# A change to a kernel

A Trainium2 kernel in raw Bass. Each change is traced through the code before it is run; then its result is given, and at the end why.

## The inputs

From the reference program:

~~~python
D_MODEL = 2048
BATCH = 1
SEQ = 256
DEPTH = 2
CHUNK = 64
RET_WIDTH = D_MODEL // 2
RET_HEADS = 4
RET_HEAD_DIM = RET_WIDTH // RET_HEADS
ROPE_BASE = 10000.0
RET_GN_EPS = 1e-5
RWKV_WIDTH = D_MODEL - RET_WIDTH
RWKV_HEAD_DIM = 64
RWKV_HEADS = RWKV_WIDTH // RWKV_HEAD_DIM
RWKV_LN_EPS = 64e-5
DECAY_RANK = _rwkv_lora_rank(1.8, 0.5)
ICLR_RANK = _rwkv_lora_rank(1.8, 0.5)
VRES_RANK = _rwkv_lora_rank(1.3, 0.5)
GATE_RANK = _rwkv_lora_rank(0.6, 0.8)
RET_IN = 4 * RET_WIDTH
RWKV_IN = 3 * RWKV_WIDTH + DECAY_RANK + ICLR_RANK + GATE_RANK
EVEN_IN = RET_IN + RWKV_IN
LRU_WIDTH = D_MODEL
LRU_BLOCK = 256
LRU_BLOCKS = LRU_WIDTH // LRU_BLOCK
CONV_WIDTH = 4
LRU_C = 8.0
D_FF = 4 * D_MODEL
NORM_EPS = 1e-6
N_EVEN = (DEPTH + 1) // 2
N_ODD = DEPTH // 2
kernel_name = 'hybrid_retention_rwkv7_rglru_trunk'
~~~

The reference program's inputs, by name, type and shape:

~~~text
x: float32 [1, 256, 2048]
ev_norm: float32 [1, 2048]
ev_w_in: float32 [1, 2048, 7456]
ev_w_out: float32 [1, 2048, 2048]
rw_mu: float32 [1, 3360]
rw_w0: float32 [1, 1024]
rw_w2: float32 [1, 64, 1024]
rw_a0: float32 [1, 1024]
rw_a2: float32 [1, 64, 1024]
rw_g2: float32 [1, 160, 1024]
rw_k_k: float32 [1, 1024]
rw_k_a: float32 [1, 1024]
rw_r_k: float32 [1, 16, 64]
rw_lnx_w: float32 [1, 1024]
rw_lnx_b: float32 [1, 1024]
rw_v0: float32 [0, 1024]
rw_v1: float32 [0, 1024, 32]
rw_v2: float32 [0, 32, 1024]
od_norm: float32 [1, 2048]
od_w_in: float32 [1, 2048, 4096]
od_conv_w: float32 [1, 4, 2048]
od_conv_b: float32 [1, 2048]
od_gx_w: float32 [1, 8, 256, 256]
od_gx_b: float32 [1, 2048]
od_ga_w: float32 [1, 8, 256, 256]
od_ga_b: float32 [1, 2048]
od_lam: float32 [1, 2048]
od_w_out: float32 [1, 2048, 2048]
ff_norm: float32 [2, 2048]
ff_w1: float32 [2, 2048, 8192]
ff_w2: float32 [2, 8192, 2048]
final_norm: float32 [2048]
~~~

## The kernel

This version passes the check below. Parts that the changes do not touch are left out, as marked.

~~~python
from contextlib import ExitStack
import concourse.bass as bass
from concourse import mybir
ALU = mybir.AluOpType
ACT = mybir.ActivationFunctionType
AX_X = mybir.AxisListType.X
F32 = mybir.dt.float32
F32R = mybir.dt.float32r
P = 128
T = 256
HALVES = T // P
D = 2048
KT = D // P
WIDE = 512
# ... lines 15 to 42 left out
def trunk(nc, x_in, params, consts, cossin, rdecay, ev_w_in, ev_w_out, rw_w2, rw_a2, rw_g2, od_w_in, gx_w, ga_w,
          od_w_out, ff_w1, ff_w2, final_norm, out):
    ctx = ExitStack()
    with ctx:
# ... lines 47 to 49 left out
        def sem(name):
            if name not in sems:
                sems[name] = ctx.enter_context(nc.semaphore(name))
            return sems[name]
# ... lines 54 to 69 left out
        x = lasting("x", [P, HALVES, D])
# ... lines 71 to 77 left out
        ssq = lasting("ssq", [P, 4, HALVES])
        rstd = lasting("rstd", [P, HALVES])
        lam = lasting("lam", [P, 6, KT])
        stg = lasting("stg", [P, 2, HALVES, WIDE])
        junk = lasting("junk", [P, WIDE])
# ... lines 83 to 90 left out
        ret_tok = early("ret_tok", [P, 8, HALVES, WIDE])
# ... lines 92 to 110 left out
        table_d = rt("table_d", [P, RET_HEADS, HALVES, T])
        scores = rt("scores", [P, 2, HALVES, T])
        rstat, rmean, rdev = (rw("rstat", [P, HALVES, 6]), rw("rmean", [P, RET_HEADS, HALVES, 2]),
                              rw("rdev", [P, RET_HEADS, HALVES]))
# ... lines 115 to 133 left out
        hi_ready, lo_ready, unit_used = sem("hi_ready"), sem("lo_ready"), sem("unit_used")
        t_done = [sem("t_done0"), sem("t_done1")]
        x_landed = [sem(f"x_landed{k}") for k in range(4)]
        x_updated, ssq_done = sem("x_updated"), sem("ssq_done")
# ... lines 138 to 140 left out
        def wait_count(eng, s, value):
            if not isinstance(value, int) or value > 0:
                eng.wait_ge(s, value)
# ... lines 144 to 147 left out
        def split_hi(act, n, j, wide=WIDE):
            act.wait_ge(raw_landed[j % RING], 16 * (2 * n + j // RING + 1))
            wait_count(act, unit_used, 8 * n + j - RING + 1)
            act.activation(w_hi[:, j % RING, :, 0:wide], raw[:, j % RING, :, 0:wide], ACT.Copy).then_inc(hi_ready, 1)
        def split_lo(dve, n, j, wide=WIDE):
            dve.wait_ge(hi_ready, 8 * n + j + 1)
            dve.tensor_tensor(w_lo[:, j % RING, :, 0:wide], raw[:, j % RING, :, 0:wide],
                              w_hi[:, j % RING, :, 0:wide], ALU.subtract).then_inc(lo_ready, 1)
        def multiply_part(pe, n, part, lhs, bank, wide=WIDE):
# ... lines 157 to 167 left out
        def multiply_unit(pe, n, j, lhs, bank, wide=WIDE):
            for part in range(4 * j, 4 * j + 4):
                multiply_part(pe, n, part, lhs, bank, wide)
        def sp_group(sp, g, w, row0, col0, side=None):
            for j in range(UNITS):
                row = row0 + (D // 2 if j < UNITS // 2 else -(D // 2)) if g.get("swap") else row0
                load_unit(sp, g["n"], j, w, row, col0, g["wide"])
                if side:
                    side("sp", sp, j)
        def pe_group(pe, g, lhs, prev=None, side=None):
            if g["free"]:
                pe.wait_ge(*g["free"])
            for j in range(UNITS):
                if j == 2 and prev:
                    pe_post(pe, prev)
                if callable(g["need"]):
                    g["need"](pe, j)
                elif g["need"] is not None and j in (0, 6):
                    pe.wait_ge(lhs_ready, g["need"][j // 6])
                multiply_unit(pe, g["n"], j, lhs, g["bank"], g["wide"])
                if side:
                    side("pe", pe, j)
        def act_group(act, g, prev=None, side=None):
            for j in range(UNITS):
                split_hi(act, g["n"], j, g["wide"])
                if j == 2 and prev:
                    act_evacuate(act, prev)
                if j == 5 and prev:
                    act_after_transpose(act, prev)
                if side:
                    side("act", act, j)
        def dve_group(dve, g, prev=None, side=None):
            for j in range(UNITS):
                split_lo(dve, g["n"], j, g["wide"])
                if j == 2 and prev:
                    dve_evacuate(dve, prev)
                if j == 5 and prev:
                    dve_after_transpose(dve, prev)
                if j == 7 and prev:
                    dve_finish_norm(dve, prev)
                if side:
                    side("dve", dve, j)
        def act_evacuate(act, g):
            if g["post"] in ("square", "z"):
                act.wait_ge(unit_used, 8 * (g["n"] + 1))
                act.wait_ge(rstd_ready, g["norm"])
                wait_count(act, t_done[g["bank"]], g["tused"])
                for h in range(HALVES):
                    last = act.activation(stg[:, g["bank"], h, 0:g["wide"]], acc[2 * g["bank"] + h][:, 0:g["wide"]],
                                          g.get("func", ACT.Relu if g["post"] == "square" else ACT.Copy),
                                          scale=rstd[:, h:h + 1])
                    last.then_inc(stg_written, 1)
        def pool_square(pool, g):
            pool.wait_ge(stg_written, 2 * g["stg"] + 2)
            s = stg[:, g["bank"], :, :]
            pool.tensor_tensor(s, s, s, ALU.mult).then_inc(squared, 1)
        def pe_post(pe, g):
            b = g["bank"]
            if g["post"] == "x":
                if not g["transposed"]:
                    return
                if g.get("loaded"):
                    pe.wait_ge(x_landed[g["col"] // WIDE], 16)
                else:
                    pe.wait_ge(x_updated, g["xu"] + 1)
                src = lambda h, c: x[:, h, g["col"] + c * P:g["col"] + (c + 1) * P]
            else:
                if g["post"] == "square":
                    pe.wait_ge(squared, g["hid"] + 1)
                else:
                    pe.wait_ge(stg_written, 2 * g["stg"] + 2)
                src = lambda h, c: stg[:, b, h, c * P:min((c + 1) * P, g["wide"])]
            if g["tp"]:
                pe.wait_ge(*g["tp"])
            for c in range(-(-g["wide"] // P)):
                for h in range(HALVES):
                    s = src(h, c)
# ... lines 245 to 267 stand in the diff
            if g["post"] == "square":
                act.wait_ge(t_done[b], g["tused"] + 1)
                for c in range(2):
                    t = (hidA_hi if g["g"] < 2 else hidB_hi)[:, (4 * g["g"] + 2 * c) % 8:(4 * g["g"] + 2 * c) % 8 + 2, :]
                    act.activation(t, tp[2 * b + c][:, :].rearrange("p (c t) -> p c t", c=2), ACT.Copy).then_inc(t_hi, 1)
        def dve_evacuate(dve, g):
            if g["post"] == "x" and not g.get("loaded"):
                dve.wait_ge(unit_used, 8 * (g["n"] + 1))
                for h in range(HALVES):
                    xs = x[:, h, g["col"]:g["col"] + WIDE]
                    last = dve.tensor_tensor(xs, acc[2 * g["bank"] + h][:, :], xs, ALU.add)
                last.then_inc(x_updated, 1)
        def dve_after_transpose(dve, g):
            b = g["bank"]
            if g["post"] == "x":
                if g["transposed"]:
                    for c in range(4):
                        kt = g["col"] // P + c
                        dve.wait_ge(t_hi, g["thi"] + 2 * (c // 2) + 2)
                        last = dve.scalar_tensor_tensor(xT_lo[:, kt, :], tp[2 * b + c // 2][:, (c % 2) * T:(c % 2 + 1) * T],
                                                        pcol(g["gain"], kt), xT_hi[:, kt, :], ALU.mult, ALU.subtract)
                        last.then_inc(lhs_ready, 1)
                if g["col"] == 3 * WIDE and g.get("summed", True):
                    dve.wait_ge(ssq_done, HALVES * (g["xs"] + 1))
                    dve.tensor_reduce(rstd[:, :], ssq[:, :, :].rearrange("p g h -> p h g"), AX_X, ALU.add).then_inc(var_ready, 1)
                    dve.wait_ge(var_ready, 2 * g["norm"] - 1)
                    dve.tensor_scalar(rstd[:, :], rstd[:, :], 1.0 / D, NORM_EPS, ALU.mult, ALU.add).then_inc(var_ready, 1)
            if g["post"] == "square":
                for c in range(2):
                    k = (4 * g["g"] + 2 * c) % 8
                    a, l = (hidA_hi, hidA_lo) if g["g"] < 2 else (hidB_hi, hidB_lo)
                    dve.wait_ge(t_hi, g["thi"] + c + 1)
                    dve.tensor_tensor(l[:, k:k + 2, :], tp[2 * b + c][:, :].rearrange("p (c t) -> p c t", c=2),
                                      a[:, k:k + 2, :], ALU.subtract).then_inc(lhs_ready, 1)
            if g["post"] == "z":
                for c in range(-(-g["wide"] // (2 * P))):
                    dve.wait_ge(t_done[b], g["tused"] + 1)
                    g["move"](dve, c, tp[2 * b + c]).then_inc(z_ready, 1)
        def dve_finish_norm(dve, g):
            if g["post"] == "x" and g["col"] == 3 * WIDE and g.get("summed", True):
                dve.wait_ge(std_ready, g["norm"])
                dve.reciprocal(rstd[:, :], rstd[:, :]).then_inc(rstd_ready, 1)
        def step(role, eng, g, w, row0, col0, lhs, prev, side=None):
            if role == "sp":
                sp_group(eng, g, w, row0, col0, side)
            elif role == "pe":
                pe_group(eng, g, lhs, prev, side)
            elif role == "act":
                act_group(eng, g, prev, side)
            elif role == "dve":
                dve_group(eng, g, prev, side)
            elif prev and prev["post"] == "square":
                pool_square(eng, prev)
        def finish(role, eng, prev):
            if role == "pe":
                pe_post(eng, prev)
            elif role == "act":
                act_evacuate(eng, prev)
                act_after_transpose(eng, prev)
            elif role == "dve":
                dve_evacuate(eng, prev)
                dve_after_transpose(eng, prev)
                dve_finish_norm(eng, prev)
            elif role == "pool" and prev["post"] == "square":
                pool_square(eng, prev)
        def load_posts(gain):
            return [dict(post="x", loaded=True, transposed=True, gain=gain, col=k * WIDE, bank=k % 2, wide=WIDE,
                         tused=k // 2, tp=(lhs_ready, 4 * (k - 1)) if k > 1 else None, xu=0, xs=k, thi=4 * k,
                         lhs=4 * k, norm=1) for k in range(4)]
        def residual(c, k, gain, q=0, last=True):
            return dict(n=c["n"] + k, bank=k % 2, post="x", col=k * WIDE, transposed=last and gain is not None, gain=gain,
                        summed=last, wide=WIDE, tused=c["tused"][k % 2] + k // 2, xu=c["xu"] + k, xs=c["xs"] + k,
                        thi=c["thi"] + 4 * k, lhs=c["lhs"] + 4 * k, tp=(lhs_ready, c["lhs"] + 4 * max(k - 1, 0)),
                        norm=c["norm"] + 1)
        def mlp_group(c, q, g, gain):
            n, lhs0 = c["n"] + 8 * q, c["lhs"] + 8 * q
            if g < 4:
                free = (x_updated, c["xu"] + 4 * (q - 1) + g + 3) if g < 2 else (stg_written, 2 * (c["stg"] + 4 * q + g - 1))
                return dict(n=n + g, bank=g % 2, post="square", g=g, wide=WIDE, free=free, need=(c["lhs"] - 4, c["lhs"]),
# ... lines 347 to 350 left out
            at = dict(n=n + 4, tused=[t + 2 * q + 2 for t in c["tused"]], xu=c["xu"] + 4 * q, xs=c["xs"], thi=c["thi"] + 8 * q + 8,
                      lhs=lhs0 + 8, norm=c["norm"])
            r = residual(at, k, gain, last=last)
            r["free"] = (stg_written, 2 * (c["stg"] + 4 * q + g - 1)) if k < 2 else (x_updated, at["xu"] + k - 1)
# ... lines 355 to 371 left out
        def after_mlp(c, gain):
            t = 4 if gain else 0
            return dict(n=c["n"] + 32, tused=[v + 8 + t // 2 for v in c["tused"]], stg=c["stg"] + 16, hid=c["hid"] + 16,
                        xu=c["xu"] + 16, xs=c["xs"] + 4, thi=c["thi"] + 32 + 4 * t, lhs=c["lhs"] + 32 + 4 * t,
# ... lines 376 to 380 left out
        rho_t, em_t = junk[:, 0:T], junk[:, T:2 * T]
# ... lines 382 to 386 left out
        LORA = dict(n=0, bank=0, post="z", wide=LORA_W, free=None, need=(12, 16), tused=2, stg=0, norm=1,
                    tp=(lhs_ready, 16), move=lora_move)
        def rkv(i, odd):
# ... lines 390 to 392 left out
            return dict(n=1 + v, bank=1 - odd, post="z", wide=WIDE, need=None, stg=1 + v, norm=1, move=move,
# ... lines 394 to 396 left out
        RET_N, RET_STG = 7, 7
        def once(eng, name, count):
            eng.wait_ge(sem(name), count)
# ... lines 400 to 414 left out
        def over_chunks(col, wide=P):
            return con[:, col:col + wide].rearrange("p (o n) -> p o n", o=1).broadcast_to((P, NCHUNK, wide))
# ... lines 417 to 483 left out
        def dve_front_sum(dve, q, bank=acc[0]):
            dve.wait_ge(sem("kk_sum_done"), q + 1)
            dve.tensor_scalar(nrm_t, bank[:, 0:T], 1e-24, None, ALU.max).then_inc(sem("kk_sum_read"), 1)
# ... lines 487 to 506 left out
        def act_front_square(act, q):
            act.wait_ge(sem("mixed"), 3 * q + 3)
            act.activation(b_t, z_at(q, K_BLOCK), ACT.Square, scale=pcol_at("k_k", q)).then_inc(sem("kk_square"), 1)
        def act_front_tanh(act, q, bank=acc[1]):
# ... lines 511 to 519 left out
        def act_front_root(act, q):
            act.wait_ge(sem("kk_sum_read"), q + 1)
# ... lines 522 to 528 left out
        def pe_front_lora(pe, q, bank=acc[1]):
# ... lines 530 to 534 left out
        def pe_front_sum(pe, q, bank=acc[0]):
# ... lines 536 to 538 left out
            mm(bank[:, 0:T], ones, b_t).then_inc(sem("kk_sum_done"), 1)
        def pe_mean(pe, n, bank=acc[0]):
# ... lines 541 to 543 left out
        def pe_variance(pe, n, bank=acc[0]):
# ... lines 545 to 549 left out
        def dve_centre(dve, n, bank=acc[0]):
            dve.wait_ge(sem("mean_done"), n + 1)
            dve.scalar_tensor_tensor(cen_t, bank[:, 0:T], -1.0 / CHUNK, out_t, ALU.mult, ALU.add).then_inc(sem("centred"), 1)
        def act_centre_square(act, n):
            act.wait_ge(sem("centred"), n + 1)
            act.activation(csq_t, cen_t, ACT.Square).then_inc(sem("centred_square"), 1)
        def dve_variance(dve, n, bank=acc[0]):
# ... lines 557 to 570 left out
        def dve_gate(dve, own, n, bank=acc[0]):
# ... lines 572 to 599 left out
        def rwkv_dve(dve, p, norm, front):
            g, q = RET_N + p, p + 1
# ... lines 602 to 623 left out
            split_lo(dve, g, 2)
            split_lo(dve, g, 3)
            for l in range(1, LEVELS):
# ... lines 627 to 633 left out
                if l == 2:
                    split_lo(dve, g, 4)
# ... lines 636 to 643 left out
                if l == 4:
                    split_lo(dve, g, 5)
# ... lines 646 to 652 left out
            split_lo(dve, g, 6)
            if norm:
                dve_result_lo(dve, p - 1)
            for c in range(NCHUNK - 1):
# ... lines 657 to 669 left out
                if c == 0:
                    split_lo(dve, g, 7)
                if c == 1 and front:
                    dve_front_kk(dve, front_own, q)
            if front:
                dve.wait_ge(sem("inv_t_done"), LEVELS * (p + 1))
                dve_front_keys(dve, q)
                split_lo(dve, g + 1, 0)
# ... lines 678 to 681 left out
                split_lo(dve, g + 1, 1)
            own.end()
        def rwkv_act(act, p, norm, front):
            g, q = RET_N + p, p + 1
# ... lines 686 to 689 left out
            split_hi(act, g, 2)
            split_hi(act, g, 3)
# ... lines 692 to 699 left out
            for l in range(LEVELS):
# ... lines 701 to 705 left out
                if l == 1:
                    split_hi(act, g, 4)
                    if front:
                        act_front_tanh(act, q)
                if l == 2:
                    split_hi(act, g, 5)
                if l == 3:
                    if norm:
                        act_result_hi(act, p - 1)
                    split_hi(act, g, 6)
# ... lines 716 to 718 left out
            for c in range(NCHUNK):
# ... lines 720 to 723 left out
                if c == 0:
                    split_hi(act, g, 7)
                    if front:
                        act_front_root(act, q)
                if front:
# ... lines 729 to 731 left out
                    if c == 2:
                        split_hi(act, g + 1, 0)
# ... lines 734 to 736 left out
            for h in range(HALVES):
                act.activation(ret_tok[:, bass.ds(p, 1), h, :].rearrange("p o n -> p (o n)"), acc[2 + h][:, :], ACT.Copy,
                               scale=rstd[:, h:h + 1]).then_inc(stg_written, 1)
            if front:
                split_hi(act, g + 1, 1)
        def more(pe, p, parts, m):
            due = min(32, parts[0] + m)
            for part in range(parts[1], due):
                multiply_part(pe, RET_N + p, part, xT, 1)
            parts[:] = due, max(due, parts[1])
        def rwkv_pe(pe, p, norm, front, parts):
# ... lines 748 to 766 left out
            last.then_inc(sem("tokens_done"), 1)
            if norm:
                pe_variance(pe, p - 1)
            more(pe, p, parts, 2)
            pe.wait_ge(sem("seen_ready"), 3 * p + 3)
            for c in range(NCHUNK):
                last = nc.tensor.transpose(tp[3][:, c * P:(c + 1) * P], beta_bd[:, c, :], ident)
            last.then_inc(sem("tokens_done"), 1)
            more(pe, p, parts, 2)
            pe.wait_ge(sem("inv_start"), p + 1)
            for c in range(NCHUNK):
                last = nc.tensor.transpose(tp[1][:, c * P:(c + 1) * P], key_bd[:, c, :], ident)
            last.then_inc(sem("inv_t_done"), 1)
            if front:
                pe_front_lora(pe, p + 1)
            pe.wait_ge(sem("tokens_ready"), 3 * p + 2)
            for l in range(1, LEVELS):
                more(pe, p, parts, 1)
                pe.wait_ge(sem("level_ready"), 5 * p + l)
                pe.wait_ge(sem("inv_t_ready"), LEVELS * p + l)
                for c in range(NCHUNK):
                    last = mm(tp[2][:, c * P:(c + 1) * P], level_a[:, c, :], inv_t[:, c, :])
                last.then_inc(sem("y_done"), 1)
                more(pe, p, parts, 2)
                pe.wait_ge(sem("w_ready"), 5 * p + l)
                if l > 1:
                    pe.wait_ge(sem("inv_ready"), 4 * p + l - 1)
                for c in range(NCHUNK):
                    last = mm(tp[1][:, c * P:(c + 1) * P], key_bd[:, c, :], beta_bd[:, c, :])
                last.then_inc(sem("inv_t_done"), 1)
                if l < LEVELS - 1:
                    for c in range(NCHUNK):
                        last = mm(tp[0][:, c * P:(c + 1) * P], beta_bd[:, c, :], key_bd[:, c, :])
                    last.then_inc(sem("inv_done"), 1)
                if l == 3 and front:
                    pe_front_sum(pe, p + 1)
            pe.wait_ge(sem("tokens_ready"), 3 * p + 3)
            for c in range(NCHUNK):
                s, v = state[:, c % 2, :], v_tok[:, c, :]
                if c:
                    pe.wait_ge(sem("state_ready"), 3 * p + c)
                    mm(tp[2][:, 0:P], kappa_bd[:, c, :], s, last=False)
                mm(tp[2][:, 0:P], seen_v[:, c, :], v, first=(c == 0)).then_inc(sem("rhs_done"), 1)
                if c == 0:
                    if front:
                        pe.wait_ge(sem("kk_sum_read"), p + 2)
                    else:
                        pe.wait_ge(sem("gated"), p)
                    mm(acc[0][:, 0:T], ones, sq_t).then_inc(sem("bonus_done"), 1)
                more(pe, p, parts, 1)
                if c == 0:
                    pe.wait_ge(sem("inv_t_ready"), LEVELS * (p + 1))
                pe.wait_ge(sem("rhs_ready"), NCHUNK * p + c + 1)
                mm(tp[3][:, 0:P], inv_t[:, c, :], rhs_u[:, :]).then_inc(sem("u_done"), 1)
                more(pe, p, parts, 1)
                pe.wait_ge(sem("u_ready"), NCHUNK * p + c + 1)
                if c < NCHUNK - 1:
                    mm(tp[0][:, 0:P], key_tok[:, c, :], v, last=False)
                    mm(tp[0][:, 0:P], beta_tok[:, c, :], u_bd[:, :], first=False).then_inc(sem("state_done"), 1)
                y = tp[1][:, c * CHUNK:(c + 1) * CHUNK]
                if c:
                    mm(y, s, chunks(rho_t)[:, c, :], last=False)
                mm(y, v, seen_y[:, 1, c, :], first=(c == 0), last=False)
                last = mm(y, u_bd[:, :], seen_y[:, 0, c, :], first=False)
            last.then_inc(sem("out_done"), 1)
            more(pe, p, parts, 32)
        def first_front(role, eng, j):
            if role == "dve":
                if j == 0:
                    once(eng, "masks_landed", 16)
                    rwkv_prepare_dve(eng)
                if j == 5:
# ... lines 839 to 844 stand in the diff
                    dve_front_key(eng, own, 0)
                    dve_front_kk(eng, own, 0)
            elif role == "act":
                if j == 3:
                    rwkv_prepare_act(eng)
                if j == 6:
# ... lines 851 to 856 stand in the diff
            elif role == "pe":
                if j == 6:
                    once(eng, "masks_landed", 16)
                    once(eng, "lora_inputs", 4)
                    eng.wait_ge(stg_written, 12)
                    pe_front_sum(eng, 0, acc[2])
                    pe_front_lora(eng, 0, acc[3])
        def even_in(role, eng, prev, parts):
            step(role, eng, LORA, ev_w_in, 0, RET_IN + 3 * RET_W, xT, prev)
            if role == "sp":
                eng.dma_start(con[:, P:], consts[:, P:]).then_inc(sem("masks_landed"), 16)
            step(role, eng, rkv(0, 0), ev_w_in, 0, RET_IN, xT, LORA)
            with eng.Fori(0, 2) as i:
# ... lines 870 to 881 stand in the diff
            if role == "pe":
                more(eng, 0, parts, 4)
        def rwkv(role, eng, parts):
            LAST = RW_BLOCKS - 1
            if role == "sp":
                with eng.Fori(0, RW_BLOCKS) as p:
                    for j in range(UNITS):
                        load_unit(eng, RET_N + p, j, ev_w_in, 0, p * WIDE)
            elif role == "pool":
                once(eng, "rw_zeroed", 11)
                once(eng, "masks_landed", 16)
                load_front_lora(eng, 0)
                load_gate_lora(eng, 0)
                once(eng, "lora_done", 1)
                load_front_lora(eng, 1)
                rwkv_pool(eng, 0, False, True)
                with eng.Fori(1, 4) as p:
                    rwkv_pool(eng, p, True, True)
                load_cos_sin(eng)
                for p in range(4, RW_BLOCKS):
                    rwkv_pool(eng, p, True, p < LAST - 1, turns=2 * (p - 4))
            elif role == "dve":
                once(eng, "z_ready", 14)
                dve_front_keys(eng, 0)
                dve_front_kappa(eng, 0)
                dve_front_rho(eng, 0)
                rwkv_dve(eng, 0, False, True)
                with eng.Fori(1, LAST) as p:
                    rwkv_dve(eng, p, True, True)
                rwkv_dve(eng, LAST, True, False)
            elif role == "act":
                rwkv_act(eng, 0, False, True)
                with eng.Fori(1, LAST) as p:
                    rwkv_act(eng, p, True, True)
                rwkv_act(eng, LAST, True, False)
            elif role == "pe":
                parts[0] = 0
                once(eng, "z_ready", 14)
                rwkv_pe(eng, 0, False, True, parts)
                with eng.Fori(1, LAST) as p:
                    rwkv_pe(eng, p, True, True, [0, 0])
                rwkv_pe(eng, LAST, True, False, [0, 0])
        def ret_view(kind, h, half=None, part=None):
            group, c0 = 2 * kind + h // 2, (h % 2) * 2 * P + (part or 0) * P
            c1 = c0 + (2 * P if part is None else P)
            return ret_tok[:, group, :, c0:c1] if half is None else ret_tok[:, group, half, c0:c1]
        ret_cos, ret_sin = z[:, V_BLOCK:V_BLOCK + 2, 0:P], z[:, V_BLOCK:V_BLOCK + 2, P:2 * P]
        rot_a, rot_b = (z[:, V_BLOCK + i, :].rearrange("p (h n) -> p h n", h=HALVES) for i in (2, 3))
        def load_cos_sin(pool):
            once(pool, "bonus_ready", 2)
            pool.dma_start(z[:, V_BLOCK:V_BLOCK + 2, :], cossin.rearrange("(h p) a c -> p h (a c)", p=P))\
                .then_inc(sem("cs_landed"), 16)
        def rotate_step(pool, item, i):
            t1, t2 = (ret_view(item % 2, item // 2, part=part) for part in range(2))
            products, rotated = sem("rotation_products"), sem("rotated")
            if item == 0 and i == 0:
                once(pool, "bonus_ready", 4)
                once(pool, "stg_written", 2 * (RET_STG + 4))
                once(pool, "cs_landed", 16)
            if i == 0 and item:
                pool.wait_ge(rotated, 2 * item)
            if i in (2, 3):
                pool.wait_ge(products, 4 * item + i - 1)
            if i == 4:
                pool.wait_ge(products, 4 * item + 4)
            out, a, b, op = ((rot_a, t1, ret_sin, ALU.mult), (rot_b, t2, ret_sin, ALU.mult), (t1, t1, ret_cos, ALU.mult),
                             (t2, t2, ret_cos, ALU.mult), (t1, t1, rot_b, ALU.subtract), (t2, t2, rot_a, ALU.add))[i]
            pool.tensor_tensor(out, a, b, op).then_inc(products if i < 4 else rotated, 1)
        RET_DONE = 2 * (RET_STG + 8)
        LAST = RW_BLOCKS - 1
        QK_BANKS = ((2, 3), (0, 1), (2, 3), (0, 1))
        OUT_BANKS = (tp[2], tp[3], tp[0], tp[1])
# ... lines 954 to 957 left out
        def retention(role, eng, g, w):
# ... lines 959 to 961 left out
            elif role == "pool":
# ... lines 963 to 970 left out
            elif role == "dve":
                def mask(h):
# ... lines 973 to 976 left out
                    eng.tensor_tensor(scores[:, h % 2, :, :], SCORE_BANKS[h][:, :].rearrange("p (m n) -> p m n", m=HALVES),
                                      table_d[:, h, :, :], ALU.mult).then_inc(sem("scores_ready"), 1)
                def stats(h):
                    once(eng, "ret_out_done", h + 1)
                    for i in range(HALVES):
                        eng.bn_stats(rstat[:, i, :], OUT_BANKS[h][:, i * T:(i + 1) * T]).then_inc(sem("ret_stats"), 1)
                    once(eng, "ret_stats", 4 * h + 2)
                    for i in range(HALVES):
# ... lines 985 to 989 left out
                def norm(a):
# ... lines 991 to 993 left out
                    for h in (2 * a, 2 * a + 1):
                        for i in range(HALVES):
# ... lines 996 to 999 left out
                for j in range(2):
                    split_lo(eng, n, j)
                mask(0)
                dve_variance(eng, LAST, acc[2])
                split_lo(eng, n, 2)
# ... lines 1005 to 1008 left out
                split_lo(eng, n, 3)
# ... lines 1010 to 1015 left out
                split_lo(eng, n, 4)
# ... lines 1017 to 1019 left out
                split_lo(eng, n, 5)
                norm(1)
                split_lo(eng, n, 6)
# ... lines 1023 to 1026 left out
                split_lo(eng, n, 7)
            elif role == "act":
# ... lines 1029 to 1037 left out
                split_hi(eng, n, 0)
                split_hi(eng, n, 1)
# ... lines 1040 to 1042 left out
                split_hi(eng, n, 2)
                split_hi(eng, n, 3)
# ... lines 1045 to 1048 left out
                split_hi(eng, n, 4)
                for a in range(2):
# ... lines 1051 to 1053 left out
                    split_hi(eng, n, 5 + a)
# ... lines 1055 to 1058 left out
                split_hi(eng, n, 7)
            elif role == "pe":
                def turn(bank, view, name):
                    for part in range(2):
                        for half in range(HALVES):
# ... lines 1064 to 1070 left out
                def score(h):
                    once(eng, "qk_ready", 2 * h + 2)
                    for m in range(HALVES):
# ... lines 1074 to 1077 left out
                def weigh(h):
                    once(eng, "scores_ready", h + 1)
                    for i in range(HALVES):
# ... lines 1081 to 1119 left out
                weigh(3)
                project(16)
                for h in range(RET_HEADS):
                    once(eng, "y_gated", h + 1)
                    turn(Y_BANKS[h], lambda half, part: y_ret(h, half)[:, part * P:(part + 1) * P], "y_turned")
                for j in range(4, UNITS):
                    once(eng, "ret_split", j - 3)
                    multiply_unit(eng, n, j, mixed, 0)
        C_EVEN_OUT = dict(n=15, tused=(6, 5), xu=0, xs=4, thi=16, lhs=16, norm=1)
        def mixed(kt):
            return hid((kt + KT // 2) % KT)
        def even_out_group(k):
            return dict(residual(C_EVEN_OUT, k, "ff_norm0"), swap=True, need=None,
                        free=None if k < 2 else (x_updated, C_EVEN_OUT["xu"] + k - 1))
        def even_projection(role, eng):
            retention(role, eng, even_out_group(0), ev_w_out)
            for k in range(1, 4):
                step(role, eng, even_out_group(k), ev_w_out, 0, k * WIDE, mixed, even_out_group(k - 1))
            return even_out_group(3)
        def out_projection(role, eng, c, w, gain, free, tp_first, need, prev=None, side=None):
            def g(k):
                r = residual(c, k, gain)
                r["free"] = free(k) if k < 2 else (x_updated, c["xu"] + k - 1)
                r["need"] = need if k == 0 else None
                if k < 2 and tp_first:
                    r["tp"] = tp_first
                return r
            for k in range(4):
                step(role, eng, g(k), w, 0, k * WIDE, hid, prev, side if k == 0 else None)
                prev = g(k)
            return prev
        C_MLP0 = dict(n=19, tused=(8, 7), stg=15, hid=0, xu=4, xs=8, thi=32, lhs=32, norm=2)
        C_ODD = after_mlp(C_MLP0, "od_norm")
        ODD_STG, ODD_Z = C_ODD["stg"], 14
        def branch(v):
            k = v % 4
            def move(dve, c, bank):
                return dve.tensor_copy(x_raw[:, 4 * k + 2 * c:4 * k + 2 * c + 2, CONV - 1:],
                                       bank[:, :].rearrange("p (c t) -> p c t", c=2))
            if v < 2:
                free, tp_free = (x_updated, C_ODD["xu"] - 1 + v), (lhs_ready, C_ODD["lhs"])
            else:
                free, tp_free = (stg_written, 2 * (ODD_STG + v - 1)), (z_ready, ODD_Z + 2 * (v - 1))
            if 3 <= v <= 6:
                tp_free = (sem("gates_read"), 8 * (v - 2))
            if 4 <= v <= 7:
                free = (sem("gates_read"), 8 * (v - 3))
            return dict(n=C_ODD["n"] + v, bank=v % 2, post="z", wide=WIDE, free=free, tp=tp_free, move=move,
                        need=(C_ODD["lhs"] - 4, C_ODD["lhs"]) if v == 0 else None, stg=ODD_STG + v, norm=C_ODD["norm"],
                        tused=C_ODD["tused"][v % 2] + v // 2, func=ACT.Gelu_apprx_tanh if v >= 4 else ACT.Copy)
        def branch_step(role, eng, v, prev):
            step(role, eng, branch(v), od_w_in, 0, (D if v < 4 else 0) + (v % 4) * WIDE, xT, prev,
                 odd_side(v) if v >= 2 else None)
        def prepare_lambda(role, eng):
            src = par[:, COLS["lam"][0]:COLS["lam"][0] + KT]
            a, e, zz, z2, q, out8 = (lam[:, i, :] for i in range(6))
            if role == "dve":
                own = Own(eng, "lambda_own")
                own(eng.tensor_scalar(zz, src, -1.0, None, ALU.mult))
                own(eng.tensor_tensor(a, src, zz, ALU.max))
                own(eng.tensor_scalar(out8, zz, 0.0, None, ALU.max))
                once(eng, "lambda_exp", 1)
                own(eng.tensor_scalar(q, e, 2.0, None, ALU.add))
                own(eng.reciprocal(q, q))
                own(eng.tensor_tensor(zz, e, q, ALU.mult))
                own(eng.tensor_tensor(z2, zz, zz, ALU.mult))
                own(eng.tensor_scalar(q, z2, 1.0 / 15, None, ALU.mult))
                for odd in (13, 11, 9, 7, 5, 3):
                    own(eng.scalar_tensor_tensor(q, q, 1.0 / odd, z2, ALU.add, ALU.mult))
                own(eng.scalar_tensor_tensor(q, q, 1.0, zz, ALU.add, ALU.mult))
                own(eng.scalar_tensor_tensor(out8, q, 2.0, out8, ALU.mult, ALU.add))
                eng.tensor_scalar(out8, out8, -LRU_C, None, ALU.mult).then_inc(sem("lambda_ready"), 1)
# ... lines 1192 to 1198 stand in the diff
            for i in taps:
                j = CONV - 1 - i
                for b in (2 * n, 2 * n + 1):
                    view, tap = x_raw[:, b, j:j + T], par[:, COLS["conv_w"][0] + KT * j + b:COLS["conv_w"][0] + KT * j + b + 1]
                    if i == 0:
                        ins = dve.tensor_scalar(conv[:, b, :], view, tap, pcol("conv_b", b), ALU.mult, ALU.add)
                    else:
                        ins = dve.scalar_tensor_tensor(conv[:, b, :], view, tap, conv[:, b, :], ALU.mult, ALU.add)
                    ins.then_inc(sem("conv_step"), 1)
                once(dve, "conv_step", 8 * n + 2 * i + 2)
        def odd_gate_banks(v, n):
            b = v % 2
            return (tp[2 * b], tp[2 * b + 1]) if n % 2 == 0 else (acc[2 - 2 * b], acc[3 - 2 * b])
        def odd_gates_pe(pe, v, n):
            once(pe, "conv_step", 8 * n + 8)
            once(pe, f"gate_w_landed{n % 2}", 32 * (n // 2 + 1))
            if n % 2 == 0:
                once(pe, "z_ready", ODD_Z + 2 * (v - 1))
            else:
                once(pe, "stg_written", 2 * (ODD_STG + v))
            for i in range(2):
                for jh in range(2):
                    for ih in range(2):
                        last = nc.tensor.matmul(odd_gate_banks(v, n)[i][:, jh * T:(jh + 1) * T],
                                                gate_w[:, n % 2, i, ih, jh * P:(jh + 1) * P],
                                                conv[:, 2 * n + ih, :], start=(ih == 0), stop=(ih == 1))
            last.then_inc(sem("gates_done"), 1)
        def odd_gates_act(act, v, n):
            once(act, "gates_done", n + 1)
            for i, (t, bias) in enumerate(((gate_x, "gx_b"), (gate_a, "ga_b"))):
                for jh in range(2):
                    act.activation(t[:, 2 * n + jh, :], odd_gate_banks(v, n)[i][:, jh * T:(jh + 1) * T], ACT.Sigmoid,
                                   bias=pcol(bias, 2 * n + jh)).then_inc(sem("gates_read"), 1)
        def load_gate_w(sp, n):
            if n >= 2:
                once(sp, "gates_done", n - 1)
            for i, w in enumerate((gx_w, ga_w)):
                sp.dma_start(gate_w[:, n % 2, i, :, :], w[n].rearrange("(i p) j -> p i j", p=P))\
                   .then_inc(sem(f"gate_w_landed{n % 2}"), 16)
        def odd_product(role, eng, k):
            a, c = ((hidA_hi, hidA_lo) if k < 2 else (hidB_hi, hidB_lo)), 4 * (k % 2)
            if role == "pool":
                once(eng, "scanned", k + 1)
                once(eng, "z_ready", ODD_Z + 8 + 2 * (k + 1))
                eng.tensor_tensor(quad(gate_t, k), quad(gate_t, k), x_raw[:, 4 * k:4 * k + 4, CONV - 1:], ALU.mult)\
                   .then_inc(sem("odd_mixed"), 1)
            elif role == "act":
                once(eng, *(("root_in", k + 3) if k < 2 else ("scanned", k + 1)))
                once(eng, "odd_mixed", k + 1)
                eng.activation(a[0][:, c:c + 4, :], quad(gate_t, k), ACT.Copy).then_inc(sem("odd_hi"), 1)
            elif role == "dve":
                once(eng, "odd_hi", k + 1)
# ... lines 1251 to 1256 stand in the diff
                    act.activation(t[:, kt, :], gate_a[:, kt, :], func, scale=lam[:, 5, kt:kt + 1]).then_inc(sem(name), 1)
        def odd_roots(act, k):
            once(act, "root_in", k + 1)
            act.activation(quad(gate_t, k), quad(gate_t, k), ACT.Sqrt, scale=-1.0).then_inc(sem("roots_ready"), 1)
        def odd_root_input(dve, k):
            once(dve, "squares_ready", k + 1)
            dve.scalar_tensor_tensor(quad(gate_t, k), quad(gate_a, k), 1.0, quad(gate_t, k), ALU.add, ALU.mult)\
               .then_inc(sem("root_in"), 1)
            dve.memset(quad(conv, k)[:, :, 0:1], 0.0).then_inc(sem("restarts_set"), 1)
        def odd_scan(dve, k):
            once(dve, "inputs_ready", k + 1)
            once(dve, "restarts_set", k + 1)
            flat = lambda t: quad(t, k).rearrange("p c t -> p (c t)")
            dve.tensor_tensor_scan(flat(gate_t), flat(conv), flat(gate_x), 0.0, ALU.mult, ALU.add).then_inc(sem("scanned"), 1)
        def odd_pool(pool):
            def bx(k):
                once(pool, "gates_read", 8 * (k + 1))
                pool.tensor_tensor(quad(gate_x, k), quad(gate_x, k), quad(conv, k), ALU.mult).then_inc(sem("bx_ready"), 1)
            for k in range(4):
                bx(k)
                once(pool, "decays_ready", 4 * k + 4)
                once(pool, "tangents_ready", 4 * k + 4)
                pool.tensor_tensor(quad(gate_a, k), quad(conv, k), quad(conv, k), ALU.mult).then_inc(sem("squares_ready"), 1)
                once(pool, "roots_ready", k + 1)
                pool.tensor_tensor(quad(gate_x, k), quad(gate_x, k), quad(gate_t, k), ALU.mult).then_inc(sem("inputs_ready"), 1)
                if k == 3:
                    odd_product("pool", pool, 0)
                    odd_product("pool", pool, 1)
            for k in (2, 3):
                odd_product("pool", pool, k)
        def odd_side(v):
            def side(role, eng, j):
                if role == "dve":
                    if v == 2 and j == 0:
                        eng.memset(x_raw[:, :, 0:CONV - 1], 0.0).then_inc(sem("odd_zeroed"), 1)
                        once(eng, "odd_zeroed", 1)
                    if v <= 5 and j in (0, 1, 3, 4):
                        once(eng, "z_ready", ODD_Z + 2 * (v - 1))
                        odd_conv(eng, 2 * (v - 2) + j // 3, (0, 1) if j % 3 == 0 else (2, 3))
                    if 4 <= v <= 7 and j == 6 - (v == 7):
                        odd_root_input(eng, v - 4)
                    if 5 <= v <= 7 and j == 2:
                        odd_scan(eng, v - 5)
                    if v == 7 and j == 7:
                        odd_scan(eng, 3)
                    if v == 8 and j in (0, 1, 3, 6):
                        odd_product("dve", eng, (0, 1, 3, 6).index(j))
                elif role == "act":
                    if 3 <= v <= 6 and j == 7:
                        for n in (2 * (v - 3), 2 * (v - 3) + 1):
                            odd_gates_act(eng, v, n)
                    if 4 <= v <= 7 and j == 3:
                        odd_decays(eng, v - 4)
                    if 5 <= v <= 7 and j == 0:
                        odd_roots(eng, v - 5)
                    if v == 7 and j == 6:
                        odd_roots(eng, 3)
                    if v == 7 and j == 7:
                        odd_product("act", eng, 0)
                    if v == 8 and j in (0, 1, 6):
                        odd_product("act", eng, (0, 1, 6).index(j) + 1)
                elif role == "pe":
                    if 3 <= v <= 6 and j in (1, 4):
                        odd_gates_pe(eng, v, 2 * (v - 3) + j // 4)
                elif role == "sp":
                    if v == 2 and j in (0, 1):
                        load_gate_w(eng, j)
                    if 3 <= v <= 5 and j == 6 or 4 <= v <= 6 and j == 1:
                        load_gate_w(eng, 2 * (v - 2) if j == 6 else 2 * (v - 3) + 1)
            return side
        C_ODD_OUT = dict(C_ODD, n=C_ODD["n"] + 8, tused=[t + 4 for t in C_ODD["tused"]])
        C_MLP1 = dict(n=C_ODD["n"] + 12, tused=[t + 6 for t in C_ODD["tused"]], stg=C_ODD["stg"] + 8, hid=C_ODD["hid"],
                      xu=C_ODD["xu"] + 4, xs=C_ODD["xs"] + 4, thi=C_ODD["thi"] + 16, lhs=C_ODD["lhs"] + 16,
# ... lines 1330 to 1358 left out
        def _(sp):
            sp.dma_start(ident, consts[:, CIDENT:CIDENT + P]).then_inc(tables_landed, 16)
            for k in range(4):
                sp.dma_start(x[:, :, k * WIDE:(k + 1) * WIDE],
                             x_in[:, k * WIDE:(k + 1) * WIDE].rearrange("(h p) n -> p h n", p=P)).then_inc(x_landed[k], 16)
# ... lines 1364 to 1370 left out
            for k in range(4):
                for h in range(HALVES):
                    sp.wait_ge(out_ready, HALVES * k + h + 1)
                    sp.dma_start(out[h * P:(h + 1) * P, k * WIDE:(k + 1) * WIDE],
                                 x[:, h, k * WIDE:(k + 1) * WIDE]).then_inc(out_stored, 16)
            sp.wait_ge(out_stored, 16 * 4 * HALVES)
# ... lines 1377 to 1385 left out
        def _(dve):
# ... lines 1387 to 1392 left out
            for k in range(4):
                for h in range(HALVES):
                    xs = x[:, h, k * WIDE:(k + 1) * WIDE]
                    dve.scalar_tensor_tensor(xs, xs, rstd[:, h:h + 1], gain_row[:, k * WIDE:(k + 1) * WIDE],
# ... lines 1397 to 1425 left out
def kernel(**inputs):
# ... lines 1427 to 1434 left out
    table = dict(mu=a["rw_mu"], w0=a["rw_w0"], a0=a["rw_a0"], k_k=a["rw_k_k"], k_a=a["rw_k_a"], r_k=a["rw_r_k"],
# ... lines 1436 to 1453 left out
~~~

## The check

Each version is built for the chip and then run in the instruction-level simulator with its race detector on. The run must end, and the outputs must be finite and agree with the reference within bounds. A version can fail by a data race, a semaphore race, a deadlock, NaN or inf, wrong values, a read of memory that it has not written, or a refusal by the build. The simulator fills memory that was never written with NaN and refuses most reads of bytes that still belong to an earlier tile.

## Change 1, to the kernel above

~~~diff
--- before.py
+++ after.py
@@ -245,23 +245,29 @@
                     last = nc.tensor.transpose(tp[2 * b + c // 2][0:s.shape[1], (c % 2) * T + h * P:(c % 2) * T + (h + 1) * P],
                                                s, ident)
             last.then_inc(t_done[b], 1)
+        def act_squares(act, g, col):
+            for h in range(HALVES):
+                if g.get("loaded"):
+                    act.wait_ge(x_landed[col // WIDE], 16)
+                else:
+                    act.wait_ge(x_updated, g["xu"] + 1)
+                wait_count(act, ssq_done, HALVES * g["xs"] + h)
+                act.activation(junk[:, :], x[:, h, col:col + WIDE], ACT.Square,
+                               accum_out=ssq[:, col // WIDE, h:h + 1]).then_inc(ssq_done, 1)
         def act_after_transpose(act, g):
             b = g["bank"]
             if g["post"] == "x" and g.get("summed", True):
-                for h in range(HALVES):
-                    if g.get("loaded"):
-                        act.wait_ge(x_landed[g["col"] // WIDE], 16)
-                    else:
-                        act.wait_ge(x_updated, g["xu"] + 1)
-                    wait_count(act, ssq_done, HALVES * g["xs"] + h)
-                    act.activation(junk[:, :], x[:, h, g["col"]:g["col"] + WIDE], ACT.Square,
-                                   accum_out=ssq[:, g["col"] // WIDE, h:h + 1]).then_inc(ssq_done, 1)
+                if not g.get("loaded"):
+                    act_squares(act, g, g["col"])
                 if g["transposed"]:
                     act.wait_ge(t_done[b], g["tused"] + 1)
                     for c in range(4):
                         kt = g["col"] // P + c
                         act.activation(xT_hi[:, kt, :], tp[2 * b + c // 2][:, (c % 2) * T:(c % 2 + 1) * T], ACT.Copy,
                                        scale=pcol(g["gain"], kt)).then_inc(t_hi, 1)
+                if g.get("loaded") and g["col"] == 3 * WIDE:
+                    for k in range(4):
+                        act_squares(act, dict(g, xs=g["xs"] - 3 + k), k * WIDE)
                 if g["col"] == 3 * WIDE and g.get("summed", True):
                     act.wait_ge(var_ready, 2 * g["norm"])
                     act.activation(rstd[:, :], rstd[:, :], ACT.Sqrt).then_inc(std_ready, 1)
@@ -839,6 +845,7 @@
                     once(eng, "z_ready", 12)
                     dve_front_mix(eng, 0)
                 if j == 7:
+                    split_lo(eng, RET_N, 0)
                     own = Own(eng, "front_own", 0, 7)
                     dve_front_sum(eng, 0, acc[2])
                     dve_front_decay(eng, own, 0)
@@ -851,6 +858,7 @@
                     act_front_square(eng, 0)
                     act_front_v(eng, 0)
                 if j == 7:
+                    split_hi(eng, RET_N, 0)
                     act_front_tanh(eng, 0, acc[3])
                     act_front_exp(eng, 0)
                     act_front_root(eng, 0)
@@ -870,12 +878,11 @@
                 step(role, eng, rkv(i, 1), ev_w_in, 0, RET_IN + (2 * i + 1) * WIDE, xT, rkv(i, 0))
                 step(role, eng, rkv(i + 1, 0), ev_w_in, 0, RET_IN + (2 * i + 2) * WIDE, xT, rkv(i, 1))
             step(role, eng, rkv(2, 1), ev_w_in, 0, RET_IN + 5 * WIDE, xT, rkv(2, 0), first_front)
-            for j in range(2):
-                if role == "act":
-                    split_hi(eng, RET_N, j)
-                elif role == "dve":
-                    split_lo(eng, RET_N, j)
-            if role == "pe":
+            if role == "act":
+                split_hi(eng, RET_N, 1)
+            elif role == "dve":
+                split_lo(eng, RET_N, 1)
+            elif role == "pe":
                 eng.wait_ge(sem("tanh_ready"), 2)
                 more(eng, 0, parts, 4)
             finish(role, eng, rkv(2, 1))
@@ -1192,7 +1199,6 @@
             else:
                 once(eng, "lambda_own", 2)
                 eng.activation(e, a, ACT.Exp, scale=-1.0).then_inc(sem("lambda_exp"), 1)
-                once(eng, "lambda_ready", 1)
         def quad(t, i, n=4):
             return t[:, n * i:n * i + n, :]
         def odd_conv(dve, n, taps):
@@ -1251,6 +1257,7 @@
                 eng.tensor_tensor(a[1][:, c:c + 4, :], quad(gate_t, k), a[0][:, c:c + 4, :], ALU.subtract)\
                    .then_inc(sem("odd_split"), 1)
         def odd_decays(act, k):
+            once(act, "lambda_ready", 1)
             once(act, "bx_ready", k + 1)
             for t, func, name in ((conv, ACT.Exp, "decays_ready"), (gate_t, ACT.Tanh, "tangents_ready")):
                 for kt in range(4 * k, 4 * k + 4):
~~~

### Trace

1. The hunks in order.
 - Hunk 1: the squares move into `act_squares(act, g, col)`. Residual posts call it at the old place. Loaded posts run all four columns at `col == 3 * WIDE`, after the copies to `xT_hi`. It touches `junk`, `ssq`, `ssq_done`, `x_landed`, `x_updated`.
 - Hunk 2: DVE runs `split_lo(eng, RET_N, 0)` at j == 7 of `first_front`, ahead of `dve_front_sum(eng, 0, acc[2])`. It touches `w_lo` slot 0, `lo_ready`, and the program place of the `acc[2]` read.
 - Hunk 3: ACT runs `split_hi(eng, RET_N, 0)` at j == 7, ahead of `act_front_tanh(eng, 0, acc[3])`. It touches `w_hi` slot 0, `hi_ready`.
 - Hunk 4: after the step only unit 1 is split; the PE branch becomes an `elif`.
 - Hunks 5 and 6: `once(act, "lambda_ready", 1)` moves from `prepare_lambda` to the head of `odd_decays`.

2. Hunk 1, counts. `load_posts` gives `xs=k`, so the last post has xs = 3, and `dict(g, xs=g["xs"] - 3 + k)` gives 0, 1, 2, 3. The waits `HALVES * g["xs"] + h` are therefore 0, 1, 2, ..., 7, and each is met by the preceding square's own increment. DVE waits `ssq_done` at `HALVES * (3 + 1)` = 8, as before. Each call waits `x_landed[col // WIDE]` with its own column, so the bytes of `x` are there. `ssq[:, col // WIDE, h:h + 1]` still covers all eight entries before the reduce.

3. Hunk 1, does the delay close a cycle? At the last post ACT waits `t_done`, makes four `t_hi` increments, then squares, then waits `var_ready` 2. DVE waits `t_hi`, makes `lhs_ready`, then waits `ssq_done` 8 and makes `var_ready` twice. PE for k > 1 waits `lhs_ready` 4(k-1), which no square feeds. No cycle. `junk` is rewritten only after the `ssq_done` wait on the previous square. Residual posts keep their order: square first, then copies, with the same `x_updated` value. This hunk is sound in what is printed; the place where the load posts are called is left out.

4. Hunks 5 and 6. The printed ACT read of `lam[:, 5, ...]` that needs `out8` is in `odd_decays`, as `scale=lam[:, 5, kt:kt + 1]`. The wait now stands directly before it, and the value 1 stays met for later k. `prepare_lambda` on ACT reads only `a` (after `lambda_own` 2) and writes `e`. Closed.

5. Hunks 2 and 3, can the earlier splits hang? `split_hi(act, 7, 0)` waits `raw_landed[0]` at 16 * 15 and `unit_used` at 56 - RING + 1. The factor 2n + j // RING implies RING = 4, so the second wait is 53: the fifth unit of group 6. PE passes that unit before its j == 6 side work, so the wait needs nothing from the front. SP goes straight from group 6 to `load_unit(eng, RET_N + p, ...)`; the waits in `load_unit` are left out. DVE then waits `hi_ready` 57, which ACT raises before `act_front_tanh`. `split_lo(6, 7)` already waited for `hi_ready` 56, after ACT's j == 6 work, so nothing there leans on DVE's j == 7 work. No deadlock shows.

6. The counters. `hi_ready` still rises 56, 57, 58 on ACT alone and `lo_ready` likewise on DVE alone. Unit 1 waits `unit_used` 54, also before the PE side at j == 6. Slot 0's old reader is unit 4 of group 6, covered by 53. The splits themselves are right.

7. What did the old place of `split_lo(7, 0)` order? PE, after the step, runs `eng.wait_ge(sem("tanh_ready"), 2)` and `more(eng, 0, parts, 4)`. That calls `multiply_part(pe, RET_N + p, part, xT, 1)`, bank 1. `act_evacuate` and `dve_evacuate` read bank b as `acc[2 * b + h]`, so bank 1 is `acc[2]` and `acc[3]`. These four parts are unit 0 of group 7, by `range(4 * j, 4 * j + 4)`.

8. Who still uses those banks? At j == 6 PE issues `pe_front_sum(eng, 0, acc[2])`, which ends in `mm(bank[:, 0:T], ones, b_t).then_inc(sem("kk_sum_done"), 1)`, and `pe_front_lora(eng, 0, acc[3])`. `acc[2]` is read by DVE in `dve.tensor_scalar(nrm_t, bank[:, 0:T], 1e-24, None, ALU.max).then_inc(sem("kk_sum_read"), 1)`. `acc[3]` is read by `act_front_tanh`. PE must not write either bank before these reads end.

9. The old order for `acc[2]`: DVE issued `dve_front_sum` at j == 7, and only after the step `split_lo(7, 0)`, which raises `lo_ready` to 57. The product of unit 0 needs `w_lo` slot 0, so its wait can be no lower than 57; the body of `multiply_part` is left out. DVE's queue is strict FIFO by the Trainium skill's TensorE page, so 57 came behind the `acc[2]` read. After the change `split_lo(7, 0)` stands in front of `dve_front_sum`, and 57 says nothing about that read.

10. Does the remaining wait, `tanh_ready` 2, cover it? ACT's order at j == 7 is `split_hi`, tanh, exp, root, and the printed ACT wait on the DVE read is `act.wait_ge(sem("kk_sum_read"), q + 1)` in `act_front_root`, after the tanh. The body of `act_front_tanh` is left out, but its place in the loop bears on this. `rwkv_act` calls it at `l == 1`, while PE issues `pe_front_sum` for the same q only at `l == 3`, after the `level_ready`, `inv_t_ready` and `w_ready` waits of the later levels. A tanh that waited for the sum's read would hold ACT at l == 1 for a sum that comes two levels later. So `tanh_ready` covers the readers of `acc[3]`, not the one of `acc[2]`.

11. Any other path? Between the sum and the product PE runs unit 7 of group 6, whose weights need `lo_ready` 56, raised by DVE before its j == 7 side work. `kk_sum_read` is waited on by PE only in `rwkv_pe`, at p + 2, long after. `split_lo(7, 1)` raises 58 behind the front, but unit 0 does not need 58. `stg_written` 12 was waited for before the sum. `finish` comes after `more`. The printed code leaves the path open.

12. The conflict: DVE may still be reading `acc[2][:, 0:T]` while PE's first group-7 matmuls start a new accumulation in `acc[2]`. The Trainium skill's PSUM page says a TensorE write and a VectorE read on one bank and quadrant at once raise `PSUM_COLLISION` and spoil the read. The read will often finish first in time, since PE has unit 7 and the tanh to get through, but no semaphore carries that order.

13. The `acc[3]` side: both tanh increments follow the reads by ACT, and PE waits for 2, so losing the order through `hi_ready` does no harm there. The state written by `dve_front_key` and `dve_front_kk` is still followed by `split_lo(7, 1)` on DVE.

14. Weighing: the squares, the lambda wait and the ring counts hold. The one fault is the lost order between `dve_front_sum`'s read of `acc[2]` and PE's write of bank 1 in `more(eng, 0, parts, 4)`. A race detector should report it before any value goes wrong. The doubt lies in the unseen bodies of `multiply_part` and `act_front_tanh`. The forecast is a data race on PSUM bank `acc[2]`.

Verdict before the run: it fails with a data race (chance of passing: 13 in 100).

### Result

The version failed with a data race.

~~~text
PsumBankConflict: PSUM bank conflict (core 0): PE WRITE(acc2) and the earlier DVE READ(acc2) both use PSUM bank 2, partitions 0-31, and nothing orders them: the earlier instruction is DVE instruction #137 and engine PE is only synchronized with DVE instructions through #136.
Prior Instruction I-5517 : DVE TensorScalarPtr wait:S[kk_sum_done]>=1 out=[dt.float32@stg_60_set+1792:[[2048, 128], [1, 256]]] in=[dt.float32@acc2_set:[[512, 128], [1, 256]], 0.000000000000000000000001] op0=AluOpType.max reverse0=False op1=AluOpType.bypass reverse1=False apply_transpose=False is_tensor_scalar_addr=False is_scalar_tensor_tensor=False is_tensor_tensor_scan=False negate_second_output=False  update:S[kk_sum_read]++1
Current Instruction I-8435 :  PE Matmult wait:S[lo_ready]>=57 out=[dt.float32@acc2_set:[[512, 128], [1, 512]]] in=[dt.float32r@w_hi_53_set:[[4096, 128], [1, 512]], dt.float32r@xT_hi_50_set:[[4096, 128], [1, 128]]] start_tensor_calc=True stop_tensor_calc=False tile_size=(128, 128) tile_position=(0, 0) 
~~~

## Trying a fix

Step 9 found it: DVE #137 is `dve_front_sum`'s read of `acc2`, and the PE Matmult waiting `lo_ready` >= 57 knows DVE only through #136. The read must precede increment 57; reordering these two DVE calls restores this and keeps the split inside `first_front`.

~~~diff
--- before.py
+++ after.py
@@ -846,7 +846,7 @@
                     dve_front_mix(eng, 0)
                 if j == 7:
-                    split_lo(eng, RET_N, 0)
                     own = Own(eng, "front_own", 0, 7)
                     dve_front_sum(eng, 0, acc[2])
+                    split_lo(eng, RET_N, 0)
                     dve_front_decay(eng, own, 0)
                     dve_front_key(eng, own, 0)
~~~

The wait for `lo_ready` 57 now covers the `acc[2]` read, and `tanh_ready` 2 still covers `acc[3]`. No count or allocation changes. The sum needs only PE's j == 6 work, and ACT raises `hi_ready` 57 before its tanh, so no cycle appears. The remaining risk is a second fault that this one hid, from the delayed squares, the moved lambda wait or a left-out body. Chance of passing: 88 in 100.

The patched version passed the check.

The pass confirms that raising `lo_ready` 57 behind the `acc[2]` read orders PE after it; the patched version was not run on a chip. The patch cures the fault. It gives up the start of DVE's unit 0 split before `kk_sum_done`. "The read must precede increment 57" holds only where `lo_ready` is to carry the order. No run tested the squares or the lambda wait alone. The printed code shows another place to mend: PE could wait for `kk_sum_read` 1 before `more(eng, 0, parts, 4)`, which would leave the split in front of the sum.

## Why change 1 failed

The deciding rule is from the Trainium skill's PSUM page: a TensorE write and a VectorE read of one bank and quadrant must not coincide. Before the change the split ran after the whole step, behind the read in DVE's in-order queue, so its increment protected the bank. On a chip the overlap would raise `PSUM_COLLISION` and spoil the read; whether timing would bring them together is not run.

The trace in hindsight. The forecast was right. Step 9 decided it, and step 12 names the pair that the message prints.

Step 9 inferred the 57 wait without the body of `multiply_part`; the message prints it. Step 10 judged `act_front_tanh`, whose body is left out, from its place in `rwkv_act`; the message settles that no wait of PE up to that matmul reaches the read. Step 5's RING = 4 is an inference from the two printed expressions, and `load_unit` is unseen; the patched version keeps the ACT split in its early place and the DVE split inside the step, and shows no deadlock. Its pass agrees with steps 2 to 4, on the squares and the lambda wait, though no run tested those hunks alone.

To carry over. When a counted increment is moved ahead of other work on its engine, list every wait on that count and check which reads and writes, such as the last read of a PSUM bank, were ordered only by standing before it.
